# A change to a kernel

A Trainium2 kernel in Tile. Each change is traced through the code before it is run; then its result is given, and at the end why.

## The inputs

From the reference program:

~~~python
D_MODEL = 1024
BATCH = 1
SEQ = 1024
DEPTH = 2
N_MIXERS = 2
N_ATTN_LAYERS = (DEPTH + N_MIXERS - 1) // N_MIXERS
N_GMLP_LAYERS = DEPTH // N_MIXERS
HEAD_DIM = 64
N_HEADS = D_MODEL // HEAD_DIM
N_KV_HEADS = N_HEADS // 4
KV_GROUP = N_HEADS // N_KV_HEADS
Q_WIDTH = N_HEADS * HEAD_DIM
KV_WIDTH = N_KV_HEADS * HEAD_DIM
QKV_WIDTH = Q_WIDTH + 2 * KV_WIDTH
Q_BLOCK = 128
ROPE_THETA = 10000.0
ROPE_PAIRS_AXIS = HEAD_DIM // 4
GRID_W = 64
GMLP_FFN = 6 * D_MODEL
GMLP_HALF = GMLP_FFN // 2
GMLP_CHUNK = 128
GMLP_GROUPS = 16
GMLP_GROUP_WIDTH = GMLP_HALF // GMLP_GROUPS
MLP_HIDDEN = 4 * D_MODEL
N_MOD = 6
EPS = 1e-6
kernel_name = "hybrid_gqa_gmlp_adaln_encoder"
_drawn_inputs = setup_inputs
def setup_inputs(seed: int = 0) -> dict:
    key = jax.random.key(seed)
    ks = jax.random.split(key, 20)
    def nrm(k, shape, scale):
        return jax.random.normal(k, shape, jnp.float32) * scale
    return {
        "x": nrm(ks[0], (BATCH, SEQ, D_MODEL), 1.0),
        "c": nrm(ks[1], (BATCH, D_MODEL), 1.0),
        "ada_w": nrm(ks[2], (DEPTH, D_MODEL, N_MOD * D_MODEL), 0.5 * D_MODEL ** -0.5),
        "ada_b": nrm(ks[3], (DEPTH, N_MOD * D_MODEL), 0.01),
        "norm1_g": 1.0 + nrm(ks[4], (DEPTH, D_MODEL), 0.05),
        "norm2_g": 1.0 + nrm(ks[5], (DEPTH, D_MODEL), 0.05),
        "attn_w_qkv": nrm(ks[6], (N_ATTN_LAYERS, D_MODEL, QKV_WIDTH), D_MODEL ** -0.5),
        "attn_q_norm_g": 1.0 + nrm(ks[7], (N_ATTN_LAYERS, HEAD_DIM), 0.05),
        "attn_k_norm_g": 1.0 + nrm(ks[8], (N_ATTN_LAYERS, HEAD_DIM), 0.05),
        "attn_w_o": nrm(ks[9], (N_ATTN_LAYERS, Q_WIDTH, D_MODEL), Q_WIDTH ** -0.5),
        "gmlp_w_in": nrm(ks[10], (N_GMLP_LAYERS, D_MODEL, GMLP_FFN), D_MODEL ** -0.5),
        "gmlp_b_in": nrm(ks[11], (N_GMLP_LAYERS, GMLP_FFN), 0.01),
        "gmlp_ln_g": 1.0 + nrm(ks[12], (N_GMLP_LAYERS, GMLP_HALF), 0.05),
        "gmlp_ln_b": nrm(ks[13], (N_GMLP_LAYERS, GMLP_HALF), 0.01),
        "gmlp_w_s": nrm(ks[14], (N_GMLP_LAYERS, GMLP_GROUPS, GMLP_CHUNK, GMLP_CHUNK), GMLP_CHUNK ** -0.5),
        "gmlp_b_s": 1.0 + nrm(ks[15], (N_GMLP_LAYERS, GMLP_GROUPS, GMLP_CHUNK), 0.05),
        "gmlp_w_out": nrm(ks[16], (N_GMLP_LAYERS, GMLP_HALF, D_MODEL), GMLP_HALF ** -0.5),
        "mlp_w_in": nrm(ks[17], (DEPTH, D_MODEL, MLP_HIDDEN), D_MODEL ** -0.5),
        "mlp_w_out": nrm(ks[18], (DEPTH, MLP_HIDDEN, D_MODEL), MLP_HIDDEN ** -0.5),
    }
def setup_inputs(seed=0):
    import zlib
    import numpy as np
    out = dict(_drawn_inputs(seed))
    spreads = {}
    factors = {'norm1_g': 3.169,
     'attn_q_norm_g': 8.0,
     'attn_k_norm_g': 8.0,
     'gmlp_b_in': 8.0,
     'gmlp_ln_g': 5.684,
     'gmlp_ln_b': 48.039,
     'gmlp_b_s': 5.513}
    for name, (base, spread) in spreads.items():
        noise = np.random.default_rng([zlib.crc32(name.encode()), seed]).standard_normal(out[name].shape)
        drawn = base * np.exp(spread * noise) if base else spread * noise
        out[name] = __import__('jax').numpy.asarray(drawn.astype(out[name].dtype))
    for name, factor in factors.items():
        out[name] = (out[name] * factor).astype(out[name].dtype)
    return out
~~~

## The kernel

This version passes the check below. Parts that the changes do not touch are left out, as marked.

~~~python
import math
from contextlib import ExitStack
import numpy as np
import concourse.bass as bass
import concourse.tile as tile
from concourse import mybir
from concourse._compat import with_exitstack
from concourse.masks import make_identity
F32 = mybir.dt.float32
F32R = mybir.dt.float32r
AF = mybir.ActivationFunctionType
ALU = mybir.AluOpType
AX = mybir.AxisListType
PSUM = bass.MemoryType.PSUM
P = 128
D = 1024
KT = 8
SEQ = 1024
HALF = 512
NH = 16
NKV = 4
HD = 64
EPS = 1e-6
CB = 512
INS = (
    "xT", "cond", "cols", "ada", "adan", "wqkv", "qkg", "wo", "wu", "wv", "bv", "ws", "wsn", "bs", "wgo", "wi",
    "wm", "rope", "sel",
)
@with_exitstack
def encoder_kernel(ctx: ExitStack, tc: tile.TileContext, t: dict, out: bass.AP):
    nc = tc.nc
    V, S, G, T = nc.vector, nc.scalar, nc.gpsimd, nc.tensor
    const = ctx.enter_context(tc.tile_pool(name="const", bufs=1))
    small = ctx.enter_context(tc.tile_pool(name="small", bufs=3))
    mem = ctx.enter_context(tc.tile_pool(name="mem", bufs=1))
    uid = [0]
    def nm(s):
        uid[0] += 1
        return f"{s}_{uid[0]}"
    def pin(ins):
        tc.keep_in_program_order(ins)
    pinned = [False]
    def hold(ins):
        if pinned[0]:
# ... lines 45 to 50 stand in the diff
    def cut(n):
        if part:
            part["es"].close()
        es = ExitStack()
        part.update(es=es, n=n, pool=es.enter_context(tc.tile_pool(name=nm("part"), bufs=1)))
    def cwide(dt=F32, shape=(1024,)):
        return part["pool"].tile([P] + list(shape), dt, tag="c", name=nm("c"), bufs=4)
    def cslot(dt=F32):
        return part["pool"].tile([P, 512], dt, tag="c", name=nm("c"), bufs=8)
    def wide(tag, dt=F32, shape=(1024,)):
        if tag == "c":
            return cwide(dt, shape)
        return mem.tile([P] + list(shape), dt, tag=tag, name=nm(tag), bufs=SLOTS[tag])
    def f32(ap):
        return ap.bitcast(F32)
    ident = const.tile([P, P], F32, name="ident")
    make_identity(nc, ident)
    identr = const.tile([P, P], F32R, name="identr")
    V.tensor_copy(identr, ident)
    ones = const.tile([P, P], F32, name="ones")
    V.memset(ones, 1.0)
    epst = const.tile([P, 1], F32, name="epst")
    V.memset(epst, EPS)
    mhalf = const.tile([P, 1], F32, name="mhalf")
    V.memset(mhalf, -0.5)
    kw = (KT, P)
    plan = [(("wo", m), kw) for m in (*range(KT), *range(WA))]
    issued = []
    def issue_w():
        key, shape = plan[len(issued)]
        raw = wide("w", F32, shape)
        src = t[key[0]]
# ... lines 83 to 85 left out
        hi = wide("s", F32R, shape)
        lo = wide("s", F32R, shape)
        S.copy(hi, raw)
        G.tensor_tensor(lo, raw, f32(hi), ALU.subtract)
# ... lines 90 to 96 left out
        k, hi, lo = issued[i]
# ... lines 98 to 106 left out
    amod = const.tile([P, 2, 2, KT], F32, name="amod")
    ngb = const.tile([P, KT], F32, name="ngb")
    cond = []
    def mod_raw(layer, j, k, tag):
        raw = wide(tag)
        return raw, nc.sync.dma_start(raw, t["ada"][layer, j * KT + k])
    def mod_load(layer, j, k, tag="w", late=True, raw=None):
# ... lines 114 to 118 left out
        ins = V.scalar_tensor_tensor(raw, raw, 1.0, cond[0], ALU.mult, ALU.mult, accum_out=acc)
        b = adab[:, layer, j, k : k + 1]
        hold(ins)
# ... lines 122 to 124 left out
        elif j == 0:
            hold(S.activation(acc, acc, AF.Identity, bias=b))
        else:
            hold(V.scalar_tensor_tensor(amod[:, layer, 0, k : k + 1], acc, ng[:, layer, 0, k : k + 1],
                                        ngb[:, k : k + 1], ALU.mult, ALU.add))
    def mod_scale(layer, which, k):
        V.scalar_tensor_tensor(amod[:, layer, which, k : k + 1], mod[:, layer, 3 * which + 1, k : k + 1],
                               1.0, ng[:, layer, which, k : k + 1], ALU.add, ALU.mult)
    pending = [(0, j, k) for j in (2, 4, 3) for k in range(KT)]
    late = [(0, 5, k) for k in range(KT)] + [(1, j, k) for j in (2, 3, 5) for k in range(KT)]
    class Slabs:
# ... lines 136 to 139 left out
        def ahead(self, n):
            while self.load and len(self.raw) < n:
                g, dt = self.load.pop(0)
                self.raw[(g, dt)] = wide("w")
                nc.sync.dma_start(self.raw[(g, dt)], t["adan"][g[0], g[1], dt])
        def step(self, bank, go):
# ... lines 146 to 153 left out
            if dt == 0:
                self.acc[g] = wide("s")
                pin(G.tensor_scalar(self.acc[g], raw, condc[:, 0:1], None, ALU.mult))
            else:
                pin(G.tensor_scalar(raw, raw, condc[:, dt : dt + 1], None, ALU.mult))
                pin(G.tensor_tensor(self.acc[g], self.acc[g], raw, ALU.add))
            if dt == KT - 1:
                self.ends.append((self.n + 3, g))
        def end(self, g, bank):
# ... lines 163 to 168 left out
            if j in (1, 4):
                which = j // 3
                V.scalar_tensor_tensor(amod[:, layer, which], mod[:, layer, j], 1.0, ng[:, layer, which],
                                       ALU.add, ALU.mult)
    slabs = Slabs([(1, 1), (1, 0), (1, 4)])
    def mod_ahead():
        layer, j, k = pending.pop(0)
        raw = wide("w")
        pin(nc.sync.dma_start(raw, t["ada"][layer, j * KT + k]))
        def rest():
            acc = mod[:, layer, j, k : k + 1]
            pin(V.scalar_tensor_tensor(raw, raw, 1.0, cond[0], ALU.mult, ALU.mult, accum_out=acc))
# ... lines 181 to 190 left out
    def rsqrt_small(ms, n):
        r = small.tile([P, n], F32, tag="r", name=nm("r"))
        if n <= 8:
            G.tensor_tensor(r, ms, mhalf.broadcast_to([P, n]), ALU.pow)
            return r
        y = small.tile([P, n], F32, tag="y", name=nm("y"), bufs=2)
        S.activation(y, ms, AF.Sqrt)
        hold(V.reciprocal(y, y))
        e = small.tile([P, n], F32, tag="e", name=nm("e"), bufs=2)
        hold(V.scalar_tensor_tensor(e, y, -0.5, y, ALU.mult, ALU.mult))
        hold(V.tensor_tensor(e, e, ms, ALU.mult))
        hold(V.scalar_tensor_tensor(r, e, 1.5, y, ALU.add, ALU.mult))
        return r
    class SquareSum:
        def __init__(self):
            self.acc = None
        def add(self, xk, eng=V):
            sq = slot()
            hold(S.activation(sq, xk, AF.Square))
            if self.acc is None:
                self.acc = sq
            else:
                hold(eng.tensor_tensor(self.acc, self.acc, sq, ALU.add))
            return sq
    def norm_rstd(sqs, bank):
        return norm_rb(norm_ss(sqs, bank), bank)
    def norm_ss(sqs, bank):
        acc = sqs.acc
        ps = bank("ss")[:, :4]
        for j in range(4):
            hold(T.matmul(ps[:, j : j + 1], acc[:, j * P : (j + 1) * P], ones[:, 0:1], start=True, stop=True))
        return norm_r(ps)
    def norm_st(sqs, bank):
        ps = bank("ss")
        for j in range(4):
            hold(T.transpose(ps[:, j * P : (j + 1) * P], sqs.acc[:, j * P : (j + 1) * P], ident))
        ss = small.tile([P, 4], F32, tag="ss", name=nm("ss"), bufs=1)
        hold(V.tensor_reduce(ss, ps.rearrange("p (j f) -> p j f", j=4), AX.X, ALU.add))
        return norm_r(ss)
    def norm_r(ps):
        ms = small.tile([P, 4], F32, tag="ms", name=nm("ms"))
        hold(V.tensor_scalar(ms, ps, 1.0 / D, EPS, ALU.mult, ALU.add))
        r = rsqrt_small(ms, 4)
        return r
    def norm_rb(r, bank, keep=False):
        ps = bank("rb")
        for j in range(4):
            hold(T.transpose(ps[:, j * P : (j + 1) * P], r[:, j : j + 1].broadcast_to([P, P]), ident))
        if keep:
            return ps
        rb = slot()
# ... lines 242 to 250 stand in the diff
        return hi
    def norm_lo(u, hi, layer, which, k):
        lo = slot(F32R)
        hold(V.scalar_tensor_tensor(lo, u, mod[:, layer, 3 * which, k : k + 1], f32(hi), ALU.add, ALU.subtract))
        return hi, lo
    def norm_hl(u, layer, which, k):
        return norm_lo(u, norm_hi(u, layer, which, k), layer, which, k)
    def norm_apply(xt, layer, which, rb):
        us, hs = [], []
        for k in range(KT + 1):
            if k < KT:
                us.append(norm_u(xt[k], layer, which, k, rb))
# ... lines 263 to 270 stand in the diff
    def norm_h(xk, layer, which, k, rb, eng):
        u = slot()
        eng.tensor_tensor(u, xk, rb, ALU.mult)
        S.activation(u, u, AF.Identity, scale=amod[:, layer, which, k : k + 1],
                     bias=mod[:, layer, 3 * which, k : k + 1])
        return u
    def forms_a(xt, layer, which, rb):
        f = {"raw": {}}
        def step(k):
            if k < KT:
                f["raw"][k] = norm_h(xt[k], layer, which, k, rb, G if k in NA else V)
            if k:
                f[("1" if k < 5 else "2", (k - 1) % 4)] = split(f["raw"][k - 1])
        f["todo"] = [lambda k=k: step(k) for k in range(KT + 1)]
        return f
    def more(f, n=1, left=0):
        while f["todo"] and (n > 0 or (left is not None and len(f["todo"]) > left)):
            f["todo"].pop(0)()
            n -= 1
    def forms_b(f, xt, layer, which, rb, order, apart=False):
        raw = f.pop("raw")
        src = {q: [None] * 4 for q in "345678"}
        src["4"] = [raw[kt + 4] for kt in range(4)]
        b12, b22, t3 = src["5"], src["3"], src["7"]
        def h(kt):
            b12[kt] = norm_h(xt[kt], layer, which, kt, rb, V)
            b22[kt] = norm_h(xt[kt + 4], layer, which, kt + 4, rb, V)
        def forms(kt):
            if kt == 0:
                h(0)
            if kt < 3:
                h(kt + 1)
            b11, b21 = raw.pop(kt), raw.pop(kt + 4)
# ... lines 304 to 310 stand in the diff
                subtract("54")
        def subtract(qs):
            for q in qs:
                while left[q]:
                    a, b = left[q].pop(0)
# ... lines 316 to 322 stand in the diff
                subtract(q)
            later(q)
        left = {"5": [], "4": []}
        return [lambda kt=kt: forms(kt) for kt in range(4)] + [lambda q=q: last(q) for q in order]
    def winograd(wsrc, npair, f, sink, first=0, hook=None, begin=None):
        kept = min(first, 2)
        loads = [2 * p for p in range(kept)] + [2 * p + 1 for p in range(kept)]
        loads += list(range(2 * kept, 2 * npair))
        raws = {}
        passing = {}
        def load():
            if loads:
                m = loads.pop(0)
                raws[m] = wide("w")
                nc.sync.dma_start(raws[m], wsrc(m))
        def load_passing(q, p):
            if kept <= p < first and q in "12":
                passing[(q, p)] = slot()
                i = 4 * int(q) - 4
                nc.sync.dma_start(passing[(q, p)], wsrc(2 * p)[:, i : i + 4])
        units = [(q, p) for q in "12" for p in range(first)]
        early = len(units)
        for p in range(npair):
            units += [(q, p) for q in ("65473" if p < first else "1265473")]
        sf = {}
        def half(p, q):
            i = int(q[1]) - 1
            return raws[2 * p + int(q[0]) - 1][:, i * 512 : (i + 1) * 512]
        def prep(i):
            q, p = units[i]
            if i + TA < early:
                load_passing(*units[i + TA])
            if (q, p) in passing:
                sf[(q, p)] = split(passing.pop((q, p)))
                return
            w_ = wide("s", F32R)
            hi, lo = w_[:, :512], w_[:, 512:]
# ... lines 360 to 424 left out
                more(f, 0, 4 if i == 0 else 0)
            run(*units[i])
            if hook:
                hook(i)
    cut(4)
    def load_x(hf, k):
        x_ = xslot()
        nc.sync.dma_start(x_, t["xT"][k * P : (k + 1) * P, hf * HALF : (hf + 1) * HALF])
        return x_
    p_x = ctx.enter_context(tc.tile_pool(name="p_x", bufs=4, space=PSUM))
    def bank_x(s, shape=(P, 512), dt=F32):
        return p_x.tile(list(shape), dt, tag="mm", name=nm(s))
    def bank_y(s, shape=(P, 512), dt=F32):
        return p_y.tile(list(shape), dt, tag="mm", name=nm(s))
    rowsum = const.tile([P, 8, NH], F32, name="rowsum")
    es_a = ctx.enter_context(ExitStack())
    ps_s = es_a.enter_context(tc.tile_pool(name="ps_s", bufs=2, space=PSUM))
    def bank_s(s, shape=(P, 512), dt=F32):
        return ps_s.tile([P, SEQ], dt, tag="s", name=nm(s))[: shape[0], : shape[1]]
    qn = {}
    kst = {}
    vt = {}
    deferred = {}
    if True:
        wq = {}
        def qkv_w(cb, kp, eng, keep=False):
            raw = qkv_hi(cb, kp, keep)
            for i in range(2):
                qkv_lo(cb, kp, raw, i, eng)
        def qkv_hi(cb, kp, keep):
            raw = wide("c", F32, (2, CB))
# ... lines 456 to 462 stand in the diff
                hold(S.copy(hi, raw[:, i]))
                wq[(cb, 2 * kp + i)] = (hi, lo)
            return raw
        def qkv_lo(cb, kp, raw, i, eng):
            hi, lo = wq[(cb, 2 * kp + i)]
            hold(eng.tensor_tensor(lo, raw[:, i], f32(hi), ALU.subtract))
        def qkv_w2(kp):
            lo = wide("c", F32R, (2, CB))
            for i in range(2):
                raw, hi = xslot(), slot(F32R)
                nc.sync.dma_start(raw, t["wqkv"][2, kp][:, i])
                hold(S.copy(hi, raw))
                hold(V.tensor_tensor(lo[:, i], raw, f32(hi), ALU.subtract))
                wq[(2, 2 * kp + i)] = (hi, lo[:, i])
        def qkv_mm(cb, kp, ps, hp, part=(0, 1)):
            for i in part:
                k = 2 * kp + i
                wh, wl = wq[(cb, k)]
                for j in range(4):
                    hh = hp[k][0][:, j * P : (j + 1) * P]
                    hl = hp[k][1][:, j * P : (j + 1) * P]
                    hold(T.matmul(ps[j], hh, wh, start=k == 0, stop=False))
                    hold(T.matmul(ps[j], hh, wl, start=False, stop=False))
                    hold(T.matmul(ps[j], hl, wh, start=False, stop=k == KT - 1))
        def banks(y):
            if not y:
                return [bank_x("qkv") for _ in range(4)]
            r = []
            for _ in range(2):
                b = ps_s.tile([P, SEQ], F32, tag="s", name=nm("qkv"))
                r += [b[:, :512], b[:, 512:]]
            return r
        def k_copies(ps):
            raws = []
            for jj in range(2):
                raw = slot()
                for i in range(2):
# ... lines 500 to 509 stand in the diff
        def values(hf, ps):
            for j in range(4):
                v_ = slot(F32R)
                vv = v_.rearrange("p (g s d) -> p g s d", g=NKV, s=2)
                pv = ps[j][:, 256:].rearrange("p (g d) -> p g d", g=NKV)
                S.copy(vv[:, :, 0], pv)
                pin(V.tensor_tensor(vv[:, :, 1], pv, f32(vv[:, :, 0]), ALU.subtract))
                vt[hf * 4 + j] = v_
        def heads(ap, nt=1):
            return ap.rearrange("p (t h d) -> p t h d", t=nt, d=HD)
        def qk_sums(src):
            ss = small.tile([P, len(src), 8], F32, tag="qss", name=nm("qss"))
            for j in range(len(src)):
                sq = slot()
# ... lines 524 to 546 stand in the diff
        def q_rope(hf, cb, src, r, js, add=None):
            for j in js:
                d = qk_rope(src[j], 0, hf * 4 + j, 1, V, add)
# ... lines 550 to 556 stand in the diff
                qk_scale(kd[j], r, j)
        def q_stage(qq, g):
            qh = []
            for j in range(2):
                q_ = qn[(2 * qq + j, g // 2)]
                src = q_[:, (g % 2) * 256 : (g % 2) * 256 + 256].rearrange("p (h d) -> p h d", h=4)
                d_ = slot(F32R)
                dv = d_.rearrange("p (h s d) -> p h s d", h=4, s=2)
                G.tensor_copy(dv[:, :, 0], src)
                G.tensor_tensor(dv[:, :, 1], src, f32(dv[:, :, 0]), ALU.subtract)
                qh.append(d_)
            return qh
        def kstacks(hf, kd, bank):
            for gp in range(2):
                pt = bank("kt")
                for j in range(4):
                    src = kd[j // 2][:, (j % 2) * 256 + gp * P : (j % 2) * 256 + (gp + 1) * P]
                    T.transpose(pt[:, j * P : (j + 1) * P], src, ident)
                for i in range(2):
                    a, b = 64 * i, 64 - 64 * i
                    hi, lo = xslot(F32R), xslot(F32R)
                    S.copy(hi[a : a + 64], pt[a : a + 64])
                    V.tensor_tensor(lo[a : a + 64], pt[a : a + 64], f32(hi[a : a + 64]), ALU.subtract)
                    S.copy(hi[b : b + 64], f32(hi[a : a + 64]))
                    S.copy(lo[b : b + 64], f32(lo[a : a + 64]))
                    kst[(2 * gp + i, hf, 0)], kst[(2 * gp + i, hf, 1)] = hi, lo
        row = wide("c")
        nc.sync.dma_start(row[0:1, :], t["cond"])
        S.activation(row[0:1, :], row[0:1, :], AF.Silu)
        xs = [load_x(0, k) for k in range(KT)]
        cond[:] = [wide("s")]
        def stay(n, src):
            dm = bank_s("dm")
            for _ in range(n):
                hold(T.matmul(dm[:, :P], ones, src[:, :P], start=True, stop=True))
# ... lines 592 to 594 left out
        for i in range(2):
            cps.append(bank_x("cb"))
            hold(T.matmul(cps[i], ones[0:1, :], row[0:1, i * 512 : (i + 1) * 512], start=True, stop=True))
# ... lines 598 to 603 left out
        for i in range(2):
            hold(S.copy(cond[0][:, i * 512 : (i + 1) * 512], cps[i]))
        hold(S.activation(condc, condc, AF.Silu))
        hold(V.scalar_tensor_tensor(ngb, adab[:, 0, 1], 1.0, ng[:, 0, 0], ALU.add, ALU.mult))
# ... lines 608 to 616 left out
        rb = slot()
        hs = []
        def first_h(k):
# ... lines 620 to 623 left out
            u = norm_u(xs[k], 0, 0, k, rb if k else rbp)
            hi = norm_hi(u, 0, 0, k)
            if k == 0:
                hold(S.copy(rb, rbp))
# ... lines 628 to 647 left out
        def tables_load():
            cs = [slot(), slot()]
# ... lines 650 to 652 left out
            for i in range(2):
                for s in range(2):
                    nc.sync.dma_start(gb[:, (2 * i + s) * HD : (2 * i + s + 1) * HD],
                                      t["qkg"][i, s : s + 1].broadcast_to([P, HD]))
            return cs, gb
        def tables(cs, gb):
            for i in range(2):
                row = []
                for s in range(2):
                    r_ = slot()
                    g_ = gb[:, (2 * i + s) * HD : (2 * i + s + 1) * HD]
                    hold(V.scalar_tensor_tensor(
                        r_.rearrange("p (a d) -> p a d", d=HD),
                        cs[s].rearrange("p (a d) -> p a d", d=HD),
                        0.125 if i == 0 else 1.0,
                        g_.unsqueeze(1).broadcast_to([P, 8, HD]), ALU.mult, ALU.mult))
# ... lines 669 to 688 left out
        ps = banks(True)
        qkv_mm(2, 0, ps, hs)
        r1 = q_copies(pq, xslot)
# ... lines 692 to 707 left out
        rr = q_sums(r1)
# ... lines 709 to 711 left out
        r2 = q_copies(ps)
# ... lines 713 to 728 left out
        rr2 = q_sums(r2)
        qkv_mm(1, 3, pq, hs1)
        r3 = q_copies(pq)
        q_rope(0, 2, r2, rr2, (0, 1))
        ps = banks(False)
        qkv_mm(2, 0, ps, hs1)
        rr = q_sums(r3)
        q_rope(0, 2, r2, rr2, (2, 3))
        r1 = r3
        qkv_mm(2, 1, ps, hs1)
    x = [[None] * KT, [None] * KT]
    on = {}
    sel = []
    ot = {}
    rT = {}
    def load_sel():
        for i in range(2):
            raw = slot(F32, (32, 512))
            nc.sync.dma_start(raw, t["sel"][:, i * 512 : (i + 1) * 512])
            sel.append(raw)
    def copy_sel():
        for i in range(2):
            s_ = slot(F32R, (32, 512))
            pin(S.copy(s_, sel[i]))
            sel[i] = s_
    def wo_sums(hf):
        ri = small.tile([P, 4, NH], F32, tag="ri", name=nm("ri"), bufs=1)
        V.reciprocal(ri, rowsum[:, 4 * hf : 4 * hf + 4])
        rs = small.tile([P, 4, 2, NH], F32R, tag="rs", name=nm("rs"), bufs=1)
        V.tensor_copy(rs[:, :, 0], ri)
        V.tensor_tensor(rs[:, :, 1], ri, f32(rs[:, :, 0]), ALU.subtract)
        pt = bank_x("rt", (32, 512), F32R)
        for j in range(4):
            T.transpose(pt[:, j * P : (j + 1) * P], rs[:, j].rearrange("p s h -> p (s h)"), identr)
        rT[hf] = slot(F32R, (32, 512))
        S.copy(rT[hf], f32(pt))
    def wo_prep(hf, dt):
        pb = bank_x("bc")
# ... lines 767 to 773 stand in the diff
    def wo_mm(m, halves, bank):
        wh, wl = load_w("wo", m)
        ps = {hf: bank("wo") for hf in halves}
        for hf in halves:
            for k in range(KT):
                hi, lo = on[(k, hf)]
                T.matmul(ps[hf], wh[:, k], hi, start=k == 0, stop=False)
                T.matmul(ps[hf], wh[:, k], lo, start=False, stop=False)
                T.matmul(ps[hf], wl[:, k], hi, start=False, stop=k == KT - 1)
        for hf in halves:
            V.scalar_tensor_tensor(x[hf][m], ps[hf], mod[:, 0, 2, m : m + 1], x[hf][m], ALU.mult, ALU.add)
            (sqA, sqB)[hf].add(x[hf][m])
    sqA, sqB = SquareSum(), SquareSum()
    with ExitStack() as es:
        def q_trans(qh, hp, qst, bank=bank_x):
            pt = bank("qt", dt=F32R)
            for h in range(2):
                for j in range(2):
                    pin(T.transpose(pt[:, (2 * h + j) * P : (2 * h + j + 1) * P],
                                    qh[j][:, (2 * hp + h) * P : (2 * hp + h + 1) * P], identr))
            d_ = slot(F32R)
            pin(S.copy(d_, f32(pt)))
            qst.append(d_)
        class Unit:
            pass
        def s_stage(u, j):
            ps = ps_s.tile([P, SEQ], F32, tag="s", name=nm("s"))
            lhs = u.qst[u.h4 // 2][:, ((u.h4 % 2) * 2 + j) * P : ((u.h4 % 2) * 2 + j + 1) * P]
            for sh in range(2):
                for s in range(2):
                    pin(T.matmul(ps[:, sh * 512 : (sh + 1) * 512], lhs, kst[(u.g, sh, s)],
# ... lines 805 to 807 left out
            u.s.append((ps, mx))
        def e_stage(u, j):
            ps, mx = u.s[j]
            p_ = wide("c")
            pin(S.activation(p_, ps, AF.Exp, bias=mx,
                             accum_out=rowsum[:, 2 * u.qq + j, u.head : u.head + 1]))
            u.p.append(p_)
        def t_stage(u, sp):
            pt = bank_x("t")
            for s in range(2):
                for j in range(2):
                    pin(T.transpose(pt[:, (2 * s + j) * P : (2 * s + j + 1) * P],
                                    u.p[j][:, (2 * sp + s) * P : (2 * sp + s + 1) * P], ident))
            hi = slot(F32R)
            pin(S.copy(hi, pt))
            u.t.append((pt, hi))
        def h_stage(u, sp):
            pt, hi = u.t[sp]
            lo = slot(F32R)
            pin(V.tensor_tensor(lo, pt, f32(hi), ALU.subtract))
            u.pt.append((hi, lo))
        def v_stage(u, sp):
            if sp == 0:
                u.po = bank_x("o", (P, 256))
            hi, lo = u.pt[sp]
            for s in range(2):
                st = 2 * sp + s
                for part, src in ((0, hi), (1, lo)):
                    pin(T.matmul(u.po, vt[st][:, u.g * P : (u.g + 1) * P], src[:, s * 256 : (s + 1) * 256],
                                 start=st == 0 and part == 0, stop=st == 7 and part == 1))
            if sp < 3:
# ... lines 839 to 845 stand in the diff
            pin(S.copy(dst, u.po[b : b + 64]))
            src = slot()[a : a + 64, :256]
            pin(S.copy(src, u.po[a : a + 64]))
            u.fin = (dst, src)
        def f_stage(u, _):
            dst, src = u.fin
            pin(G.tensor_tensor(dst, src, dst, ALU.add))
        stages = dict(s=s_stage, e=e_stage, t=t_stage, h=h_stage, v=v_stage, f=f_stage)
        units = []
        for qq in range(4):
            for g in range(NKV):
                for h4 in range(4):
                    u = Unit()
                    u.qq, u.g, u.h4, u.head = qq, g, h4, 4 * g + h4
                    u.s, u.p, u.t, u.pt = [], [], [], []
                    units.append(u)
        nu = len(units)
        late_mods = []
        nxt = []
        q_trans(qh, 0, nxt, bank_s)
        q_trans(qh, 1, nxt, bank_s)
        qkv_mm(2, 2, ps, hs1)
        units[0].qst = nxt
        s_stage(units[0], 0)
        e_stage(units[0], 0)
        qkv_mm(2, 3, ps, hs1, (0,))
        s_stage(units[0], 1)
        e_stage(units[0], 1)
        qkv_mm(2, 3, ps, hs1, (1,))
        r2 = q_copies(ps)
# ... lines 876 to 882 stand in the diff
            qn[(4 + j, 1)] = d
        def late_rope1(j):
            d = qk_rope(r1[j], 0, 4 + j, 1, G)
            qk_scale(d, rr1, j)
            qn[(4 + j, 0)] = d
        for j in range(4):
            deferred[10 + j] = lambda j=j: late_rope1(j)
            deferred[2 + 2 * j] = lambda j=j: late_sums(j)
            deferred[3 + 2 * j] = lambda j=j: late_rope(j)
        del hs, hs1, xs, xs1, rb, rb1, ps, pk, pq, rk, kd, sq0, sq1, wq, r3
        for i in range(nu + 2):
            u0 = units[i] if i < nu else None
            u1 = units[i - 1] if 0 < i <= nu else None
            u2 = units[i - 2] if i > 1 else None
            if u0:
                if i % 4 == 0:
                    qst, nxt = nxt, []
                u0.qst = qst
            for op in ORDER.split():
                f, w, j = op[0], int(op[1]), int(op[2])
                if f == "m":
                    if i in deferred:
                        deferred.pop(i)()
                    elif i == WO_AT - 6:
                        load_sel()
                    elif WO_AT <= i < WO_AT + 10:
                        if i == WO_AT:
                            copy_sel()
                        elif i == WO_AT + 1:
                            wo_sums(0)
                        else:
# ... lines 914 to 938 left out
    class Out:
# ... lines 940 to 963 left out
                for kt in range(4):
                    at(i + kt - FS - FA, self.load_f, self.units[i][:2] + (kt,))
            for i in range(0, self.n, 4):
                for kt in range(4):
                    at(i + kt - FS, self.split_f, self.units[i][:2] + (kt,))
            for i in range(self.n):
                at(i - LO, self.prep, i)
            for i, (b, q, p) in enumerate(self.units):
                if q in "67" and b < last:
                    at(i - LO + KD, self.store_kept, b, "5" if q == "6" else "3", p)
            self.todo = sorted(todo, key=lambda e: e[:2])
        def ahead(self, i):
            while self.todo and self.todo[0][0] <= i:
                _, _, fn, args = self.todo.pop(0)
                fn(*args)
        def load_w(self, b, c, p):
            a = slot()
            nc.sync.dma_start(a, self.wsrc[b, int(c[0]) - 1, int(c[1]) - 1, p // 2][:, p % 2])
            self.w[(b, c, p)] = a
        def load_w2(self, b, c, s):
            a = wide("wc"[b == self.nblk - 1], F32, (2, 512))
            nc.sync.dma_start(a, self.wsrc[b, int(c[0]) - 1, int(c[1]) - 1, s])
            for i in range(2):
                self.w[(b, c, 2 * s + i)] = a[:, i]
        def load_kept(self, *k):
            self.w[k] = slot()
            nc.sync.dma_start(self.w[k], self.kept[k])
        def store_kept(self, *k):
            nc.sync.dma_start(self.kept[k], self.w.pop(k))
        def load_f(self, k):
            b, q, kt = k
# ... lines 995 to 1001 stand in the diff
            e = G if b else V
            if q == "6":
                e.tensor_tensor(a21, a21, a22, ALU.add)
                self.w[(b, "5", p)] = self.w.pop((b, "21", p))
                e.tensor_tensor(a11, a21, a11, ALU.subtract)
            elif q == "7":
                e.tensor_tensor(a12, a12, a11, ALU.subtract)
                self.w[(b, "3", p)] = self.w.pop((b, "12", p))
                e.tensor_tensor(a11, a22, a11, ALU.subtract)
                del self.w[(b, "11", p)]
            elif q == "4":
                del self.w[(b, "22", p)]
            src = self.w.pop((b, q, p)) if q in "53" else {"1": a11, "2": a12, "6": a11, "4": a22, "7": a11}[q]
            w_ = wide("s", F32R)
            hi, lo = w_[:, :512], w_[:, 512:]
            self.sf[i] = hi, lo
            S.copy(hi, src)
            V.tensor_tensor(lo, src, f32(hi), ALU.subtract)
        def run(self, hook=None, done=None):
            for i in range(self.n):
                self.ahead(i)
                b, q, p = self.units[i]
                hi, lo = self.sf.pop(i)
                last = self.nblk - 1
                begin, end = q in "12" or q in "53" and b == last, q not in "53" or b == last - 1
                key = ("1" if q in "674" else q, p)
                if begin:
                    self.ps[key] = (bank_y if q in "23" else bank_x)("out")
                ps = self.ps[key] if not end or q in "167" else self.ps.pop(key)
                for kt in range(4):
                    th, tl = self.f[(b, q, kt)]
# ... lines 1033 to 1050 left out
        def add(self, hf, j, p, v):
            m = 2 * p + j
            V.scalar_tensor_tensor(x[hf][m], v, self.gate[:, m : m + 1], x[hf][m], ALU.mult, ALU.add)
        def take(self, i, b, q, p, ps, done):
# ... lines 1055 to 1066 left out
            if q == "1":
                if b:
                    add(0, 0, ps)
                else:
                    acc[(q, p)] = slot()
# ... lines 1072 to 1076 left out
            elif b == 0:
                acc[(q, p)] = slot()
# ... lines 1079 to 1086 left out
    def spread(tiles, dst, spare, eng):
        b11, b12, b21, b22 = (tiles[a] for a in ((0, 0), (0, 1), (1, 0), (1, 1)))
        t3 = spare()
        eng.tensor_tensor(t3, b22, b12, ALU.subtract)
        eng.tensor_tensor(b12, b12, b11, ALU.subtract)
        eng.tensor_tensor(b11, b22, b12, ALU.subtract)
        eng.tensor_tensor(b21, b21, b11, ALU.subtract)
        return [lambda: nc.sync.dma_start(dst["7"], t3), lambda: nc.sync.dma_start(dst["5"], b12),
                lambda: nc.sync.dma_start(dst["6"], b11), lambda: nc.sync.dma_start(dst["4"], b21)]
# ... lines 1096 to 1098 left out
        return [{q: dram.tile([P, 512], F32, name=nm("hf")) for q in OUT_FORMS} for _ in range(n)]
    xd = [[dram.tile([P, 512], F32, name=nm("xd")) for _ in range(KT)] for _ in range(2)]
    def spill(hf, ks=range(KT)):
# ... lines 1102 to 1108 left out
    class Halves:
# ... lines 1110 to 1125 left out
        def step(self):
# ... lines 1127 to 1133 left out
            for h in range(2):
                pin(V.scalar_tensor_tensor(raw[h], raw[h], 1.0, self.cond[h], ALU.mult, ALU.mult,
# ... lines 1136 to 1139 left out
    def mlp(layer, fs, sqs, done, hook):
# ... lines 1141 to 1145 left out
        def sink(c, m, hf):
# ... lines 1147 to 1151 left out
            if q:
# ... lines 1153 to 1155 left out
                elif q == "2" and p < FIRST:
                    quad[(m - 1, 0)] = slot()
                    nc.sync.dma_start(quad[(m - 1, 0)], hidden[p]["1"])
            else:
                tiles = {(j, h): quad.pop((m + j, h)) for j in range(2) for h in range(2)}
                stores.extend(spread(tiles, hidden[p], slot, V))
# ... lines 1162 to 1227 left out
    def add_sq(hf, m):
        sq[hf].add(x[hf][m], V if hf else G)
    def norm_hook(layer, which, bank):
        dg = []
        def hook(m):
# ... lines 1233 to 1235 left out
            elif m == HK + 2:
                fg.append(forms_a(x[0], layer, which, norm_rb(dg[0], bank)))
# ... lines 1238 to 1256 left out
    def wino_v(f, hook):
        raws = {}
        def load(p, i, half):
            odd = p % 2
            for kp in (2 * half, 2 * half + 1):
                tag = "wc"[i ^ (odd and i != half)]
                raws[(p, i, kp)] = wide(tag)
# ... lines 1264 to 1268 left out
        def prep(p, q, kt):
            w_ = wide("s", F32R)
            hi, lo = w_[:, :512], w_[:, 512:]
# ... lines 1272 to 1274 left out
            if q == "6":
                src = xslot()
                e = G if p else V
                e.tensor_tensor(a11, a11, a21, ALU.subtract)
                V.tensor_tensor(src, a22, a11, ALU.subtract)
                if p:
                    G.tensor_tensor(a12, a12, src, ALU.subtract)
                else:
                    third.append((a12, src))
            elif q == "5":
                G.tensor_tensor(a21, a21, a22, ALU.add)
# ... lines 1286 to 1290 left out
        def sink(c, cb, tt):
            S.activation(c, c, AF.Gelu)
            nc.scalar.dma_start(vd[cb][tt // 2][:, :, tt % 2].rearrange("e p c -> p e c"),
                                c.rearrange("p (e c) -> p e c", e=2))
            stats.append(lambda: V.bn_stats(st[:, tt, cb], c))
        cur = {}
        stats = []
        def done(p, q, ps):
# ... lines 1299 to 1309 left out
            dst = cur[to]
            def read(j):
                V.tensor_tensor(dst[j], ps[j], other[j], ALU.add)
                if q in "2734":
                    sink(dst[j], 2 * p + (q in "74"), j + 4 * (q in "73"))
# ... lines 1315 to 1320 left out
        banks_v, third, waiting = {}, [], []
# ... lines 1322 to 1325 left out
        for i, (p, q, kt) in enumerate(units):
# ... lines 1327 to 1362 left out
        for a, src in ((ws, t["ws"][:, i * 512 : (i + 1) * 512]),
                       (bb, t["bs"][:, i * 512 : (i + 1) * 512].broadcast_to([P, 512]))):
            a[i] = xslot()
            nc.sync.dma_start(a[i], src)
    def consts(i):
        ps = bank_y("rs")
        for j in range(4):
            T.transpose(ps[:, j * P : (j + 1) * P], wsum[:, 4 * i + j : 4 * i + j + 1].broadcast_to([P, P]), ident)
        tiles = [xslot(), xslot()]
        for ct in range(6 * i, 6 * i + 6):
            bt[ct] = tiles[(ct % 6) // 4][:, (ct % 6 % 4) * P : (ct % 6 % 4 + 1) * P]
            for g, a, n in pieces[ct]:
                V.scalar_tensor_tensor(
                    bt[ct][a : a + n], ps[a : a + n, (g % 4) * P : (g % 4 + 1) * P], lnb[a : a + n, ct : ct + 1],
                    bb[i][a : a + n, (g % 4) * P : (g % 4 + 1) * P], ALU.mult, ALU.add)
    wsum = const.tile([P, 16], F32, name="wsum")
    wsn = {}
    def sums_load(i):
        wsn[i] = slot()
# ... lines 1382 to 1384 left out
    def gmlp(f, sqB, done, hook):
# ... lines 1386 to 1407 left out
        ms = small.tile([P, 8], F32, tag="ms", name=nm("ms"))
        V.tensor_scalar(ms, mv[:, :, 1], EPS, None, ALU.add)
        r = rsqrt_small(ms, 8)
        nmr = small.tile([P, 8], F32, tag="nmr", name=nm("nmr"))
        V.scalar_tensor_tensor(nmr, mv[:, :, 0], -1.0, r, ALU.mult, ALU.mult)
# ... lines 1413 to 1427 left out
        def mix(ct, hf):
# ... lines 1429 to 1435 left out
            w_ = cslot()
            V.scalar_tensor_tensor(
                w_.rearrange("p (n q) -> p n q", n=4), ps.rearrange("p (n q) -> p n q", n=4),
                lng[:, ct : ct + 1], bt[ct].unsqueeze(1).broadcast_to([P, 4, P]), ALU.mult, ALU.add)
            mixed[(ct, hf)] = w_
        def times(p, j, hf):
            w_ = mixed[(2 * p + j, hf)]
            (V if p == 11 else G).tensor_tensor(w_, w_, us.pop((2 * p + j, hf)), ALU.mult)
            q = early((j, hf))
            if q:
                stores.append(lambda: nc.sync.dma_start(uv[p][q], w_))
        def spread_uv(p):
# ... lines 1448 to 1450 left out
            stores.extend(spread(tiles, uv[p], xslot, V if p == 11 else G))
# ... lines 1452 to 1472 left out
        n = 12 * 7
        def at_u(i):
            upto(i)
            if stores:
                stores.pop(0)()
            out_.ahead(i - n)
        upto(-1)
        for _ in winograd(lambda m: t["wu"][m], 12, f, sink, 0, at_u):
            pass
        load_xs(*XL[-1])
        def at_out(i):
            upto(n + i)
            if stores:
                stores.pop(0)()
            if i == CUT:
                cut(4)
            if i in XL:
                load_xs(*XL[i])
            if i >= out_.n - out_.tail:
                hook(i - out_.n + out_.tail)
            if i == out_.n - PRE:
                next(mlp1)
        out_.run(at_out, done)
    sqB = sq[1]
    sq[1] = SquareSum()
    mlp1_fs, mlp1_sqs = [None], [sq[1]]
    mlp1 = mlp(1, mlp1_fs, mlp1_sqs, lambda *a: store(*a), None)
    gmlp(fg[0], sqB, add_sq, norm_hook(1, 1, bank_y))
    def store(hf, m):
        nc.sync.dma_start(out[m * P : (m + 1) * P, hf * HALF : (hf + 1) * HALF], x[hf][m])
    mlp1_fs[0] = fg[1]
# ... lines 1504 to 1510 stand in the diff
LAV = 3
MT = ("w", "w", "w", "w", "w", "c", "w", "c")
SD = 15
TA = 3
FIRST = 6
OUT_PRE = 6
FS = 5
FA = 3
LO = 3
KD = 3
CUT = 8
MX = 2
LW = 5
SW = 3
WA = 6
LW2 = 2
HK = 3
LK = 4
HB = (2, 1)
HR = (2, 1)
HBV = 1
PRE = 2
WO_AT = 53
MODS = 32
RQ = 3
RW = 2
NA = (7,)
WOM = (0, 2, 1, 1, 2, 3, 4, 1)
PREP = ((0, 1, 2), (3, 4, 5), (6, 7))
ORDER = "s00 v20 t10 q10 h10 t11 e00 s01 h11 t12 h12 v21 t13 e01 h13 v22 v23 q00 f20 m00"
def _pack(inp):
# ... lines 1542 to 1550 left out
    perm = np.concatenate([np.arange(0, HD, 2), np.arange(1, HD, 2)])
    hp = (np.arange(20)[:, None] * HD + perm[None]).reshape(-1)
# ... lines 1553 to 1579 left out
    t["rope"] = rope.reshape(2, 8, P, HD).transpose(0, 2, 1, 3).reshape(2, P, 512)
# ... lines 1581 to 1602 left out
~~~

## The check

Each version is built for the chip and then run in the instruction-level simulator with its race detector on. The run must end, and the outputs must be finite and agree with the reference within bounds. A version can fail by a data race, a semaphore race, a deadlock, NaN or inf, wrong values, a read of memory that it has not written, or a refusal by the build. The simulator fills memory that was never written with NaN and refuses most reads of bytes that still belong to an earlier tile. Tile gives a tile its slot at its first write; tiles of one tag take their slots in the order in which the code first writes them, while other ready work may be reordered; a deadlock over slots is found when the kernel is built.

## Change 1, to the kernel above

~~~diff
--- before.py
+++ after.py
@@ -45,6 +45,9 @@
             pin(ins)
     def slot(dt=F32, shape=(P, 512)):
         return mem.tile(list(shape), dt, tag="t", name=nm("t"), bufs=SLOTS["t"])
+    def pair(dt=F32R):
+        w_ = wide("d", dt)
+        return w_[:, :512], w_[:, 512:]
     def xslot(dt=F32):
         return mem.tile([P, 512], dt, tag="x", name=nm("x"), bufs=SLOTS["x"])
     part = {}
@@ -242,9 +245,8 @@
         S.copy(rb, ps)
         return rb
     def norm_u(xk, layer, which, k, rb):
-        u = slot()
-        hold(V.scalar_tensor_tensor(u, xk, amod[:, layer, which, k : k + 1], rb, ALU.mult, ALU.mult))
-        return u
+        hold(V.scalar_tensor_tensor(xk, xk, amod[:, layer, which, k : k + 1], rb, ALU.mult, ALU.mult))
+        return xk
     def norm_hi(u, layer, which, k):
         hi = slot(F32R)
         hold(S.activation(hi, u, AF.Identity, bias=mod[:, layer, 3 * which, k : k + 1]))
@@ -263,8 +265,8 @@
             if k:
                 hs.append(norm_hl(us[k - 1], layer, which, k - 1))
         return hs
-    def split(src, eng=None):
-        hi, lo = slot(F32R), slot(F32R)
+    def split(src, eng=None, home=None):
+        hi, lo = home() if home else (slot(F32R), slot(F32R))
         S.copy(hi, src)
         (eng or V).tensor_tensor(lo, src, f32(hi), ALU.subtract)
         return hi, lo
@@ -304,7 +306,7 @@
             t3[kt], t2 = slot(), slot()
             V.tensor_tensor(t3[kt], b22[kt], b12[kt], ALU.subtract)
             V.tensor_tensor(t2, b11, t3[kt], ALU.add)
-            f[("6", kt)] = split(t2)
+            f[("6", kt)] = split(t2, None, pair)
             left["5"].append((b12[kt], b11))
             left["4"].append((b21, t2))
             if not apart:
@@ -316,7 +318,7 @@
                     V.tensor_tensor(a, a, b, ALU.subtract)
         def later(q):
             for kt in range(4):
-                f[(q, kt)] = split(src[q][kt])
+                f[(q, kt)] = split(src[q][kt], None, pair if q == "5" else None)
                 src[q][kt] = None
         def last(q):
             if q in left:
@@ -456,7 +458,7 @@
             nc.sync.dma_start(raw, t["wqkv"][cb, kp])
             for i in range(2):
                 if not keep:
-                    hi, lo = slot(F32R), slot(F32R)
+                    hi, lo = pair()
                 else:
                     hl = wide("s" if kp < 2 else "w", F32R)
                     hi, lo = hl[:, :CB], hl[:, CB:]
@@ -500,10 +502,15 @@
                     S.copy(raw[:, i * 256 : (i + 1) * 256], ps[2 * jj + i][:, :256])
                 raws.append(raw)
             return raws
-        def q_copies(ps, home=slot):
+        def q_copies(ps, home=None):
             raws = []
             for j in range(4):
-                raw = home()
+                if home:
+                    raw = home()
+                else:
+                    if j % 2 == 0:
+                        w_ = wide("s")
+                    raw = w_[:, (j % 2) * 512 : (j % 2) * 512 + 512]
                 S.copy(raw, ps[j])
                 raws.append(raw)
             return raws
@@ -524,23 +531,24 @@
                 S.activation(sq, src[j], AF.Square)
                 hold(V.tensor_reduce(ss[:, j], sq.rearrange("p (h d) -> p h d", d=HD), AX.X, ALU.add))
             return ss
-        def qk_rope(src, i, tt, nt=1, eng=V, add=None):
+        def qk_rope(src, i, tt, nt=1, eng=V, add=None, keep=False):
             def tab(s, a, n):
                 c = rt[i][s][:, tt * HD : (tt + nt) * HD].rearrange("p (t d) -> p t d", t=nt)[:, :, a : a + n]
                 return c.unsqueeze(2).broadcast_to([P, nt, 8 // nt, n])
-            dst, t2 = slot(), slot()
-            xv, tv = heads(src, nt), heads(t2, nt)
-            hold(eng.tensor_tensor(heads(dst, nt), xv, tab(0, 0, HD), ALU.mult))
+            dst = slot()
+            xv, dv = heads(src, nt), heads(dst, nt)
             for a, b in ((0, 32), (32, 0)):
-                hold(eng.tensor_tensor(tv[:, :, :, a : a + 32], xv[:, :, :, b : b + 32], tab(1, a, 32), ALU.mult))
-            hold((add or eng).tensor_tensor(dst, dst, t2, ALU.add))
+                hold(eng.tensor_tensor(dv[:, :, :, a : a + 32], xv[:, :, :, b : b + 32], tab(1, a, 32), ALU.mult))
+            a_ = slot() if keep else src
+            hold(eng.tensor_tensor(heads(a_, nt), xv, tab(0, 0, HD), ALU.mult))
+            hold((add or eng).tensor_tensor(dst, dst, a_, ALU.add))
             return dst
-        def qk_rstd(ss):
+        def qk_rstd(ss, eng=V):
             ms = ss.rearrange("p a b -> p (a b)")
-            hold(V.tensor_scalar(ms, ms, 1.0 / HD, EPS, ALU.mult, ALU.add))
+            hold(eng.tensor_scalar(ms, ms, 1.0 / HD, EPS, ALU.mult, ALU.add))
             return rsqrt_small(ms, ms.shape[1])
-        def q_sums(src):
-            return qk_rstd(qk_sums(src))
+        def q_sums(src, eng=V):
+            return qk_rstd(qk_sums(src), eng)
         def qk_scale(dst, r, j):
             h8 = dst.rearrange("p (h d) -> p h d", d=HD)
             G.tensor_tensor(h8, h8, r[:, j * 8 : (j + 1) * 8].unsqueeze(2).broadcast_to([P, 8, HD]), ALU.mult)
@@ -550,7 +558,7 @@
                 qk_scale(d, r, j)
                 qn[(hf * 4 + j, cb - 1)] = d
         def k_rows(hf, src):
-            return [qk_rope(src[j], 1, hf * 4 + 2 * j, 2) for j in range(2)]
+            return [qk_rope(src[j], 1, hf * 4 + 2 * j, 2, keep=True) for j in range(2)]
         def k_scale(kd, src):
             r = qk_rstd(qk_sums(src))
             for j in range(2):
@@ -767,7 +775,7 @@
         T.matmul(pb, sel[dt // 4][:, (dt % 4) * P : (dt % 4 + 1) * P], rT[hf], start=True, stop=True)
         o_ = ot.pop((dt, hf))
         V.tensor_tensor(o_, o_, pb, ALU.mult)
-        hi, lo = slot(F32R), slot(F32R)
+        hi, lo = pair() if hf else (slot(F32R), slot(F32R))
         S.copy(hi, o_)
         (G, V)[hf].tensor_tensor(lo, o_, f32(hi), ALU.subtract)
         on[(dt, hf)] = (hi, lo)
@@ -839,7 +847,10 @@
                 return
             dt, hf = u.head // 2, u.qq // 2
             if (dt, hf) not in ot:
-                ot[(dt, hf)] = slot()
+                if hf:
+                    ot[(dt, hf)] = slot()
+                else:
+                    ot[(dt, hf)], ot[(dt + 1, hf)] = pair(F32)
             a = (u.head % 2) * 64
             b = 64 - a
             dst = ot[(dt, hf)][a : a + 64, (u.qq % 2) * 256 : (u.qq % 2) * 256 + 256]
@@ -876,7 +887,7 @@
         rr2 = {}
         r1, rr1 = list(r1), rr
         def late_sums(j):
-            rr2[j] = q_sums(r2[j : j + 1])
+            rr2[j] = q_sums(r2[j : j + 1], G)
         def late_rope(j):
             d = qk_rope(r2[j], 0, 4 + j, 1, G)
             qk_scale(d, rr2[j], 0)
@@ -995,7 +1006,7 @@
             self.raw[k] = slot()
             nc.sync.dma_start(self.raw[k], self.forms[4 * b + kt][q])
         def split_f(self, k):
-            self.f[k] = split(self.raw.pop(k))
+            self.f[k] = split(self.raw.pop(k), None, pair)
         def prep(self, i):
             b, q, p = self.units[i]
             a11, a12, a21, a22 = (self.w.get((b, c, p)) for c in ("11", "12", "21", "22"))
@@ -1504,7 +1515,7 @@
     for _ in mlp1:
         pass
     part["es"].close()
-SLOTS = {"t": 58, "x": 16, "w": 4, "s": 5}
+SLOTS = {"t": 42, "x": 16, "w": 4, "s": 5, "d": 8}
 AHEAD = 1
 STAY = (10, 6, 6, 4, 6, 4)
 LA = 3
~~~

### Trace

1. The hunks in order.
- `pair`: one 1024-wide tile, tag "d", cut into two 512 halves.
- `norm_u`: writes `xk` in place, no "t" tile.
- `split`: optional `home`.
- `forms_b`/`later`: forms "6" and "5" go to `pair`.
- `qkv_hi`: non-kept weights go to `pair`.
- `q_copies`: by default two "s" tiles hold four copies.
- `qk_rope`: rotated product into `dst`, direct product over `src` unless `keep`. `qk_rstd`/`q_sums`: engine argument. `k_rows`: `keep=True`.
- `wo_prep`: half 1 into `pair`. `v_stage`: half 0 outputs share a `pair(F32)`.
- `late_sums`: GpSimd. `Out.split_f`: `pair`.
- `SLOTS`: "t" 58 to 42, "d" 8 added.

2. Space. "t" loses 16 × 2048 B = 32768 B per partition. "d" adds 8 × 4096 B = 32768 B. The sum is unchanged. `wide("d", dt)` takes the `mem.tile` branch with `bufs=SLOTS["d"]`, which exists. No space refusal.

3. `norm_u` in place. Does anyone need raw x afterwards? `norm_hi` and `norm_lo` read `u`, which is the scaled value. `first_h` passes `xs[k]`, and those names are dropped by `del hs, hs1, xs, xs1`. The residual list starts as `x = [[None] * KT, [None] * KT]`, so the residual does not inherit these tiles; its reload is in omitted lines. Later norms printed use `norm_h`, which keeps `u = slot()`. The operation reads and writes the same addresses elementwise; for k = 0 the only PSUM tensor input is `rbp`. Legal.

4. `qk_rope` arithmetic. Before: dst = x·tab0, t2 = swap(x)·tab1, sum. Now dst halves [0:32] and [32:64] are written from the swapped source first, then `a_` = src·tab0, then the sum. The two loop trips cover all 64 columns, so no NaN column remains. The overwrite of `src` follows both swapped reads, a write-after-read that Tile tracks.
Are the sums taken before src is destroyed? `rr2 = q_sums(r2)` precedes `q_rope(0, 2, r2, ...)`. `rr = q_sums(r3)` precedes `late_rope1`. `late_sums(j)` at 2+2j precedes `late_rope(j)` at 3+2j. For K, `k_scale(kd, src)` sums src after `k_rows`, and `keep=True` gives `a_ = slot()`. Values hold.

5. `q_sums(r2[j:j+1], G)`. `ms` is [P, 8] in SBUF; the GpSimd `tensor_scalar` touches no PSUM. n = 8 goes to the GpSimd pow branch. The Trainium skill's GPSIMD page says consecutive Pool instructions do not order the cores against each other, but here each core reads only its own partitions, and Tile adds the dependencies.

6. "s" slots (5) in the QKV phase. `cond[0]` holds one; the kept weights use "s" for `kp < 2`, two tiles. First r2 takes two: 5. r3 comes after `qkv_mm(1, 3, pq, hs1)`, so if the kept column block is 1, its kp 0 and 1 tiles are finished: cond + r2 + r3 = 5. The last `r2 = q_copies(ps)` follows both `q_rope(0, 2, r2, ...)` calls, which finish the old r2: cond + r3 + r2 = 5. These last until i = 9 and i = 13. Which column block is kept, and any "s" write in units 0 to 13, lie in omitted lines.

7. "d" in QKV: one non-kept column block is 4 kp × 2 = 8 pairs, exactly 8. Column block 2 has its own `qkv_w2` on "t" and "c". Whether a second block also uses the non-kept branch is not printed.

8. "d" in attention. For hf 0, dt = 0 creates 0 and 1, dt = 1 finds its key, then 2/3, 4/5, 6/7: four tiles. Heads run 0 to 15 in order, so the even dt comes first. Each [64, 256] corner is written by some head and qq in {0, 1}. They are popped by `wo_prep(0, dt)`, whose window is `WO_AT <= i < WO_AT + 10`. Half 1 reaches `wo_prep` with eight pairs after its units end, when those four are free: 8 ≤ 8.

9. "d" in the products. `forms_b` makes four "6" and four "5" pairs: 8. `wo_mm` on half 1 must finish before x is complete and the norm can run, so the `on` pairs are released first. At the end of `winograd`, p = 11 runs 1,2,6,5,4,7,3: "6" is last read at unit n-5, "5" at n-4. In gMLP, `out_.ahead(i - n)` starts group 0 splits at -5 to -2 (FS = 5), the hook following `run`, so "6" is already read; group 4 needs -1 to 2, after "5". No cycle.

10. `Out` middle trip. Group i starts its split at i-5, before unit i-5, the last reader of group i-8, is emitted. Two groups fill 8 slots, so the ninth first write waits. Can it block its own release? The waiting `S.copy(hi, src)` is unpinned, and unit i-5 reads weights prepared LO = 3 units earlier and the old group's forms. The matmul does not depend on the copy, so it can issue; the wait costs time only.

11. "t" at 42, tightest in late attention. Near i = 62: vt 8, half-1 `ot` 8, `sel` 2, `rT` 1, half-0 `on` 14 to 16, qst 1, plus a unit's four hi/lo pairs, 8. This is 42 to 44, at or above 42. Is it a cycle? A blocked `lo` of the last half-0 `on` pair waits for a slot released by `v20` of the next trip. `s00` there needs only `e00` of this trip, which precedes hi12 on ScalarE; `po`, the last `pt`, the earlier `po` and `pb` are four of four banks. So `v20` issues and releases two. `s01` of trip 63 then releases qst, and `v21` two more, which lets the last `on` pair and hi10/lo10 in. The cycle does not close on printed lines, but the margin is thin.

12. "t" late in QKV: hs1 16, vt 8, q tables 2, `wq` block 2 hi 8, `qh` 2, qn 6 is 42 at the first `q_rope(0, 2, ...)`; `qkv_mm(2, 0, ps, hs1)` then releases six before the next two rows. It fits with nothing to spare.

13. Weighing. Values, operand legality and space close. The only live risk is a slot deadlock from "t" 42, "s" 5 or "d" 8; every printed count fits or unwinds. The riskiest new access is the "t" first write near unit 61, closed by `v20` being able to issue ahead of it. The forecast is a pass, with a build-time deadlock as the main alternative.

Verdict before the run: it passes the check (chance of passing: 66 in 100).

### Result

The version passed the check. It also gave the right result on a Trainium2 chip.

## Why change 1 passed

A near version deadlocked:

~~~text
DeadlockException: Deadlock detected!
Tile d_1816_7121 (needed by I-7122, InstTensorCopy from kernel.py::779) is waiting for a slot of tag 'd' of pool 'mem' (bufs=8); all of that tag's slots are held by d_1327_5341, d_1789_6994, d_1791_7000, d_1793_7006, d_1802_7057, d_1804_7063, d_1806_7069, d_1814_7115.
Tile w_1855_7393 (needed by I-7394, InstDMACopy from kernel.py::88) is waiting for a slot of tag 'w' of pool 'mem' (bufs=4); all of that tag's slots are held by w_1845_7317, w_1846_7321, w_1847_7325, w_1848_7329.
[cut]
~~~

From that version to this one:

~~~diff
--- before.py
+++ after.py
@@ -848,5 +848,8 @@
             dt, hf = u.head // 2, u.qq // 2
             if (dt, hf) not in ot:
-                ot[(dt, hf)], ot[(dt + 1, hf)] = pair(F32)
+                if hf:
+                    ot[(dt, hf)] = slot()
+                else:
+                    ot[(dt, hf)], ot[(dt + 1, hf)] = pair(F32)
             a = (u.head % 2) * 64
             b = 64 - a
~~~

The likeliest break is tag "d", eight slots, in `wo_prep` for half 1. All eight `pair()` results must live together, since `wo_mm` reads `on[(k, hf)]` for every k. `if hf: ot[(dt, hf)] = slot()` keeps the outputs on "t"; half 0's paired outputs are matched by `on` tiles on "t". So each half puts either outputs or splits on "d", never both.

The near version paired `ot` in both halves. The message names `kernel.py::779`, which is `S.copy(hi, o_)` in `wo_prep` by the diff's own numbering. The names group as three, three, then 1814 and the waiting 1816, matching `PREP`, (0,1,2), (3,4,5), (6,7). Seven splits, dt 0 to 6, plus d_1327_5341, likely the output pair for dt 6 and 7, make eight. The split of dt 7 needs a ninth slot, but that output pair is freed only after dt 7 is read, and no split is freed before `wo_mm`, which needs dt 7. The rule, that a slot frees only after its tile's last access, comes from Tile and the message. The waiting "w" tile is likely downstream.

The trace in hindsight. Step 8 decided it: half 1 has eight pairs and nothing else on "d". It did not ask what pairing both halves' outputs would do, and step 13 put the main risk on "t" instead.

Step 6 is false: "the kept weights use "s" for `kp < 2`, two tiles". `hl = wide(...)` stands inside `for i in range(2)`, so there are four. With `cond[0]` that is five before r2, so the "5" there, with r2's two, would be seven; r2 must wait for kept weights to be read.

Steps 6, 7, 11 and 12 leaned on left-out lines. The pass settles their slot doubts about "s", "t" and "d", and step 10's waiting copy.

To carry over. When tiles move into a shared multi-tile slot tag, count the holders at the last producer step: inputs packed two to a slot stay held until both are read, beside outputs that all live until one consumer.
